# A change to a kernel

A Trainium2 kernel in raw Bass. Each change is traced through the code before it is run; then its result is given, and at the end why.

## The inputs

From the reference program:

~~~python
D_MODEL = 1024
BATCH = 1
SEQ = 512
DEPTH = 2
GRID_W = 64
CTX_LEN = 256
N_MIXERS = 2
N_MLA = (DEPTH + 1) // 2
N_HYENA = DEPTH // 2
MLA_HEADS = 16
QK_NOPE = 64
QK_ROPE = 32
QK_DIM = QK_NOPE + QK_ROPE
V_HEAD = 64
Q_LORA = 512
KV_LORA = 256
ROPE_THETA = 10000.0
Q_BLOCK = 128
HY_BANDS = 16
HY_POS_DIM = 1 + 2 * HY_BANDS
HY_FILTER_HIDDEN = 64
HY_DECAY_SLOW = math.log(100.0) / 1.5
HY_DECAY_FAST = math.log(100.0) / 0.3
HY_FILTER_INIT = 0.02
D_FF = 2816
EPS = 1e-6
F32 = jnp.float32
DEPTH_2 = 1
SSM_WIDTH = D_MODEL // 2
SSM_GROUP_SIZE = 16
SSM_GROUPS = SSM_WIDTH // SSM_GROUP_SIZE
SSM_STATE = 64
DT_MIN = 1e-3
DT_MAX = 1e-1
POOL_WIDTH = D_MODEL // 2
POOL_WINDOWS = (2, 4, 8, 16)
POOL_GROUPS = len(POOL_WINDOWS)
POOL_GROUP = POOL_WIDTH // POOL_GROUPS
N_IN = 2 * SSM_WIDTH + 2 * POOL_WIDTH + 2 * D_MODEL
_drawn_inputs = setup_inputs
def setup_inputs(seed=0):
    out = dict(first_inputs(seed))
    for name, value in second_inputs(seed + 1).items():
        if name != "x":
            out[name + "_2"] = value
    return out
def setup_inputs(seed=0):
    import zlib
    import numpy as np
    out = dict(_drawn_inputs(seed))
    spreads = {}
    factors = {'mla_g_q': 8.0,
     'hy_b_out': 8.0,
     'ffn_conv_b': 2.734,
     'b_in_2': 7.982,
     'ssm_log_dt_2': 45.384,
     'ssm_lam_re_2': 64.0,
     'ssm_lam_im_2': 38.432,
     'ssm_b_re_2': 54.736,
     'ssm_b_im_2': 58.968,
     'ssm_c_re_2': 56.36,
     'ssm_c_im_2': 55.88,
     'ssm_b_glu_2': 54.767}
    for name, (base, spread) in spreads.items():
        noise = np.random.default_rng([zlib.crc32(name.encode()), seed]).standard_normal(out[name].shape)
        drawn = base * np.exp(spread * noise) if base else spread * noise
        out[name] = jnp.asarray(drawn.astype(out[name].dtype))
    for name, factor in factors.items():
        out[name] = (out[name] * factor).astype(out[name].dtype)
    return out
~~~

## The kernel

This version passes the check below. Parts that the changes do not touch are left out, as marked.

~~~python
import math
from contextlib import ExitStack, contextmanager
import numpy as np
import concourse.bass as bass
from concourse import mybir
F32 = mybir.dt.float32
F32R = mybir.dt.float32r
ALU = mybir.AluOpType
ACT = mybir.ActivationFunctionType
AX = mybir.AxisListType
ds = bass.ds
P = 128
D = 1024
L = 512
LC = 256
LK = L + LC
KD = D // P
HEADS = 16
NOPE, ROPE, VH = 64, 32, 64
QL, KVL = 512, 256
DFF = 2816
KF = DFF // P
NUP = 2 * KF
# ... lines 24 to 41 left out
STAGES = [("dq", 4, 8), ("kv", 3, 8), ("head0", 1, 10), ("uv", 2, 8), ("heads", 7, 10), ("wo", 8, 8), ("up0", 44, 8),
# ... lines 43 to 46 left out
HEADS_AT = lambda p: FIRST_TILE["heads"] + p - 1 if p else FIRST_TILE["head0"]
# ... lines 48 to 91 left out
def build(nc, a):
    with ExitStack() as ctx:
# ... lines 94 to 107 left out
        HL = place("HL", [P, KD, L], F32R)
# ... lines 109 to 113 left out
        SC = place("SC", [P, 128], F32)
# ... lines 115 to 117 left out
        RSUM = SC[:, 16:24]
# ... lines 119 to 122 left out
        SL = place("SL", [P, 4, NM], F32)
        PW = place("PW", [P, 2, 4, NM], F32)
        RS = place("RS", [P, 16], F32)
# ... lines 126 to 136 left out
        V = r.put("V", [P, 6, HEADS * VH])
        p_at = r.at
        PR = [r.put(f"PR{i}", [P, 4, LK]) for i in range(2)]
# ... lines 140 to 150 left out
        CQS = [Region(ck_at + 4 * L * i).put(f"CQS{i}", [P, L]) for i in range(4)]
# ... lines 152 to 157 left out
        KPL = [r.put(f"KPL{i}", [P, LK], F32R) for i in range(2)]
# ... lines 159 to 171 left out
        SSQA = r.put("SSQA", [P, LK])
# ... lines 173 to 246 left out
        DROW = r.put("DROW", [1, D])
        assert r.at <= base + 4 * 3 * KD * L
        r = Region(hidl_at + 4 * KF * L)
        WN = [r.put(f"WN{i}", [P, 512]) for i in range(2)]
# ... lines 251 to 255 left out
        UA = r.put("UA", [P, 4, L])
        ZAB = r.put("ZAB", [P, 8, L])
# ... lines 258 to 262 left out
        GAB = r.put("GAB", [P, 16, L])
        PAD = 16
        ub_at = r.at
        UB = r.put("UB", [P, 4, PAD + L])
# ... lines 267 to 290 left out
        HB = SC[:, 104:120]
# ... lines 292 to 300 left out
        PS = ctx.enter_context(nc.psum_tensor("PS", [P, 8, 512], F32))
        def bank(n, w=512):
            return PS[:, n, 0:w]
# ... lines 304 to 309 left out
        tile_hi = sem("tile_hi")
        tile_split = sem("tile_split")
        tile_done = sem("tile_done")
        names = """par_in x_in0 x_in1 ctx_in c_in pack_in fpack_in mk_in0 mk_in1 mk_in2 mk_in3 mod_in0 mod_in1 tab_in
            consts silu_c mod_used mk mk_ev mk_t xadd uvp modx ab stat sqrt nt nh nl xsq fmm fa fsin
            cq_sq sq_add radd latent ckv_ev krot v_ev proj qready kready s_ready smax sexp s_tr pt pv ohi
            olo rcp pnorm resid rsq hin g_in hev hz vp tapmm window pq pqh pql he hs hs_out tv uth utl dft_o hcopy zd inv iev
# ... lines 317 to 319 left out
            half hstat hroot hroot2 hinv hsq2 hdiag hbc hnt hnh hnl rsq2 radd2 xdiag xbc oready dchain achain pchain out_done""".split()
        S = {n: sem("s_" + n) for n in names}
        FROM_ONE = "pt s_tr pv hid ml".split()
        NORMS = ["x0", "ctx", "cq", "ckx", "ckc"]
        NTILES = dict(x0=8, ctx=8, cq=4, ckx=2, ckc=2)
        NINDEX = {n: k for k, n in enumerate(NORMS)}
        NBASE, _n = {}, 0
        for n in NORMS:
            NBASE[n] = _n
            _n += NTILES[n]
        STAT_BANK = dict(x0=4, ctx=6, cq=7, ck=7)
        ROOTS = dict(x0=0, ctx=1, cq=2, ck=3)
        ROOT_AT = dict(x0=slice(0, 4), ctx=slice(4, 6), cq=slice(8, 12), ck=slice(0, 6))
        DIAGONALS = dict(x0=4, ctx=6, cq=10, ck=16)
        FIRST_DIAGONALS, FIRST_SPREADS = 16, 4
        GAIN = dict(x0=lambda k: (AB[:, 0, k:k + 1], AB[:, 1, k:k + 1]),
                    ctx=lambda k: (AB[:, 2, k:k + 1], AB[:, 3, k:k + 1]),
                    cq=lambda k: (par("gq", k), None), ckx=lambda k: (par("gkv", k), None),
# ... lines 338 to 342 left out
            return PS[:, 2 + k % 2, 0:256]
        def running_squares(stage):
            return SSQ[:, :] if stage == "down0" else bank(2)
        TMP_BANKS = dict(x0=(4, 4), ctx=(4, 5), cq=(2, 3), ckx=(2, 3), ckc=(2, 3))
# ... lines 347 to 353 stand in the diff
            return wide(0 if p else 6, LK)
        def half_gain(name, k):
            if name == "n2":
                return GG[:, k:k + 1], None
            return AB[:, 0, k:k + 1], AB[:, 1, k:k + 1]
        OUTS = dict(dq=4, kv=6, uv=12, wo=8, up0=44, down0=8, hyin=24, hyout=8, up1=44, down1=8,
# ... lines 360 to 364 left out
        RBASE = {stage: 10 * n for stage, n in HALVES.values()}
# ... lines 366 to 415 left out
        def pool_hyena(pool, split):
            for j in range(4):
                split("hyin", j)
            with pool.Fori(0, 12) as i:
                for j in range(2):
                    split("hyin", 4 + j, i, 2)
            with pool.Fori(0, 4) as i:
                for j in range(2):
                    split("hyout", j, i, 2)
        def pe_down0(pe, linear, mm3, chunk):
# ... lines 426 to 436 left out
            def filters(i):
# ... lines 438 to 442 left out
                elif i == 2:
# ... lines 444 to 467 left out
        def act_down0(act, squares, load_table):
            def window(n):
                if n >= 2:
                    act.wait_ge(S["pq"], 2 * n - 2)
                act.activation(WN[n % 2][:, :], ADEC[:, 512 * (n // 4):512 * (n // 4) + 512], ACT.Exp,
                               scale=par("tcol", n % 4)).then_inc(S["window"], 1)
            def taps_hi(n):
                if n >= 2:
                    act.wait_ge(tile_done, FILTER_AT[n // 2 - 1] + 1)
                for q, h in enumerate((PH, QH)):
                    act.wait_ge(S["pq"], 2 * n + q + 1)
                    act.copy(h[:, n % 2, :], bank(6 + q)).then_inc(S["pqh"], 1)
            def even_times(c):
                act.wait_ge(tile_done, FILTER_AT[2 * c] + 1)
                for part in range(4):
                    act.copy(HE[:, part, :], bank(2 + part)).then_inc(S["he"], 1)
# ... lines 484 to 489 left out
            act.copy(FW3N[0:HID_F, :], FW3[0:HID_F, :]).then_inc(S["achain"], 1)
            act.activation(FW3N[HID_F:P, :], FW3[HID_F:P, :], ACT.Identity, scale=-1.0).then_inc(S["achain"], 1)
# ... lines 492 to 522 left out
        def dve_down0(dve, link, residual, add_squares, columns):
            def taps(n):
# ... lines 525 to 527 left out
                ins = dve.tensor_tensor(bank(6), bank(6), WN[n % 2][:, :], ALU.mult)
                if k == 0:
                    link(ins)
                    ins = dve.tensor_tensor(PS[0:1, 6, :], PS[0:1, 6, :], DROW[0:1, 512 * c:512 * c + 512], ALU.add)
                ins.then_inc(S["pq"], 1)
# ... lines 533 to 580 left out
        def pe_hyena(pe, linear, first_halves, last_halves, mm3, chunk):
# ... lines 582 to 608 left out
            def back(n):
# ... lines 610 to 613 left out
                elif n >= 4:
                    pe.wait_ge(S["iev"], n - 3)
                for odd in range(2):
                    for m in range(4):
                        f, wave = m // 2, m % 2
                        ins = pe.matmul(PS[:, BACK_BANK[n % 4], 256 * odd:256 * odd + 256],
                                        HS[:, 2 * c + f, 2 * odd + wave, ct * P:(ct + 1) * P],
                                        G[:, 2 * f + wave, 256 * odd:256 * odd + 256], start=m == 0, stop=m == 3)
                ins.then_inc(S["inv"], 1)
# ... lines 623 to 668 left out
        BACK_BANK = (0, 1, 6, 7)
# ... lines 670 to 672 left out
        def act_hyena(act, norm_tail, squares, squares_half, load_table):
            def taken(n):
# ... lines 675 to 681 left out
                for edge, lo, hi in ((0, 1, L - 1), (1, 0, 1), (2, L - 1, L)):
                    ins = act.activation(z[:, lo:hi], src[:, lo:hi], ACT.Identity, scale=par("hcw", 24 + col),
                                         bias=HBC[:, edge, col:col + 1])
                ins.then_inc(S["hev"], 1)
            def values_hi(n):
# ... lines 687 to 689 left out
                act.copy(UTH[:, n % 4, :], bank(6 + n % 2)).then_inc(S["uth"], 1)
            def odd_spectrum(i):
                act.wait_ge(S["dft_o"], i + 1)
                for b, to in ((4, AO), (5, BO)):
                    act.copy(to[:, :], bank(b)).then_inc(S["hcopy"], 1)
            def y_hi(n):
                act.wait_ge(S["iev"], n + 1)
                act.copy(HH[:, n, :], X1[:, n, :]).then_inc(S["yhi"], 1)
# ... lines 698 to 720 left out
            for n in range(19, 23):
                taken(n)
                for k in (2 * (n - 19), 2 * (n - 19) + 1):
                    act.activation(X[:, k, :], X[:, k, :], ACT.Identity, bias=GG[:, k:k + 1], scale=1.0)
# ... lines 725 to 1031 left out
        def clear(act, block):
            act.activation(block, IDENT[:, 0:1].to_broadcast([P, block.shape[1]]), ACT.Identity, scale=0.0
                           ).then_inc(S["zero"], 1)
        def act_drives(act, n):
            if n < 4:
                clear(act, BBD[:, n // 2, 2 * (n % 2):2 * (n % 2) + 2, :, :].rearrange("p s m c -> p (s m c)"))
            if n in (6, 7):
# ... lines 1039 to 1041 left out
                for g in range(2):
                    r = row_half(g)
                    act.copy(BBD[r, part, 0, :, GC * g:GC * g + GC], BC[r, part, :, :]).then_inc(S["bb0"], 1)
# ... lines 1045 to 1047 left out
            if n in (12, 13):
                for k in range(4):
# ... lines 1050 to 1053 left out
                    act.copy(STG[k][:, :], bank(2 + k)).then_inc(S["bt_ev"], 1)
                    act.wait_ge(S["bt_ev"], c + 1)
                    act.dma_start(d_bt[:, c, :], STG[k][:, :]).then_inc(S["bt_out"], 16)
        def act_reads(act, n):
# ... lines 1058 to 1061 left out
            if n in (2, 3):
# ... lines 1063 to 1065 left out
                for g in range(2):
                    r = row_half(g)
                    act.activation(CBD[part][r, 0, :, GC * g:GC * g + GC], SCC[r, part, :, :], ACT.Identity,
                                   scale=-1.0 if part else 1.0).then_inc(S["cb0"], 1)
# ... lines 1070 to 1082 left out
        def waves(act, c):
# ... lines 1084 to 1090 left out
            act.activation(s[:, :], PHA[:, :], ACT.Sin, scale=math.pi).then_inc(S["wv"], 1)
            act.wait_ge(S["wv"], 4 * c + 2)
            act.activation(PHA[:, :], PHB[:, :], ACT.Sin, bias=SC[:, 6:7], scale=-math.pi).then_inc(S["wv"], 1)
            act.activation(co[:, :], PHB[:, :], ACT.Sin, bias=SC[:, 6:7], scale=-TWO_PI).then_inc(S["wv"], 1)
# ... lines 1095 to 1122 left out
        def sp_second(sp, ring):
# ... lines 1124 to 1139 left out
            for st, w in (("zab", "wzab"), ("ga", "wga")):
                with sp.Fori(0, 4) as i:
                    for j in range(2):
                        ring(st, a[w], j, i, 2)
# ... lines 1144 to 1152 left out
        def pool_second(pool, split):
            for st, n in (("in2a", 8), ("zab", 8), ("ga", 8), ("poolw", 1), ("glu", 4), ("gb", 8), ("branch", 8),
                          ("out2", 8)):
                for j in range(n):
                    split(st, j)
        def pe_second(pe, linear, first_halves, last_halves, mm3, chunk):
# ... lines 1159 to 1227 left out
                    pe.wait_ge(S["ybf"], j - 1)
                for k in range(4):
                    m = mm3(bank(GLU_BANK[j]), *chunk(place_of(t), k), YH[:, k, :], YL[:, k, :], k == 0, k == 3)
                m.then_inc(tile_done, 1)
            t = FIRST_TILE["gb"]
# ... lines 1233 to 1239 stand in the diff
            m.then_inc(tile_done, 1)
            for j in range(1, 8):
                fill("gb", j, 24 + j)
            def branches(j, i=0, per=0):
# ... lines 1244 to 1264 left out
        def act_second(act, norm_tail, squares, squares_half, load_table):
            norm_tail("n2")
            def fill(f, stage, j):
                act.wait_ge(tile_done, FIRST_TILE[stage] + j + 1)
                src = bank(first_bank(f))
                if f < 4:
                    ins = act.activation(UA[:, f, :], src, ACT.Identity, bias=par("bin2", f), scale=1.0)
                elif f < 8:
                    ins = act.activation(UB[:, f - 4, PAD:PAD + L], src, ACT.Identity, bias=par("bin2", f + 4), scale=1.0)
                elif f < 16:
                    ins = act.activation(ZAB[:, f - 8, :], src, ACT.Silu,
                                         bias=par("bin2", f - 4 if f < 12 else f), scale=1.0)
                else:
                    ins = act.activation(GAB[:, f - 16, :], src, ACT.Tanh, bias=HB[:, f - 16:f - 15], scale=0.5)
                ins.then_inc(S["p2ev"], 1)
            def pooled_hi(g):
                act.wait_ge(S["pool"], g + 1)
                act.copy(PLH[:, g, :], TY[g % 2][:, :]).then_inc(S["plh"], 1)
# ... lines 1283 to 1294 left out
            for j in range(8):
# ... lines 1296 to 1298 left out
                if j == 4:
                    ssm_out(1)
                    for k in range(4):
                        act.wait_ge(S["gel"], k + 1)
                        act.copy(YH[:, k, :], UA[:, k, :]).then_inc(S["yh"], 1)
            for g in range(4):
                act.wait_ge(S["ybf"], g + 1)
                act.copy(PLH[:, g, :], TY[g % 2][:, :]).then_inc(S["ybh"], 1)
            for j in range(4):
                act.wait_ge(tile_done, FIRST_TILE["glu"] + j + 1)
                act.activation(TS[j][:, :], bank(GLU_BANK[j]), ACT.Tanh, bias=HBG[:, j:j + 1],
                               scale=0.5).then_inc(S["sg"], 1)
            for j in range(4):
# ... lines 1312 to 1315 left out
                act.copy(YAH[:, j, :], TS[j][:, :]).then_inc(S["yah"], 1)
            for j in range(1, 8):
                fill(24 + j, "gb", j)
            with act.Fori(0, 4) as i:
                for j in range(2):
                    act.wait_ge(S["mrg"], i * 2 + (j + 1))
                    act.copy(MH[:, ds(i * 2 + j, 1), :].rearrange("p a n -> p (a n)"), TY[j][:, :]
# ... lines 1323 to 1332 left out
        def dve_second(dve, norm_halves, half_scale, link, add_squares, add_squares_half):
# ... lines 1334 to 1358 left out
            def scan(hh):
                for w in (WA, WB):
                    for mm in range(4):
                        for i2 in range(2):
                            m = 4 * (2 * hh + i2) + mm
                            ins = dve.tensor_tensor_scan(w[:, mm, i2, :], SL[:, 0, m:m + 1].to_broadcast([P, NC5]),
                                                         w[:, mm, i2, :], 0.0, ALU.mult, ALU.add)
                    link(ins)
# ... lines 1367 to 1506 left out
        def _(sp):
# ... lines 1508 to 1531 left out
            ring("dq", a["wdq"], 0)
# ... lines 1533 to 1536 left out
            ring("dq", a["wdq"], 1)
            for c in range(3, 5):
                mod_weights(c)
            ring("dq", a["wdq"], 2)
# ... lines 1541 to 1543 left out
            ring("dq", a["wdq"], 3)
            mod_weights(7)
            sp.dma_start(CTX[:, :, :], a["ctx"]).then_inc(S["ctx_in"], 16)
            for j in range(3):
                ring("kv", a["wdkv"], j)
            ring("head0", a["whead0"], 0)
            for j in range(2):
                ring("uv", a["wuv"], j)
# ... lines 1552 to 1610 left out
        def _(pool):
            pool.memset(ONES[:, :], 1.0).then_inc(S["pchain"], 1)
            pool.memset(SC[:, 0:1], EPS).then_inc(S["pchain"], 1)
            pool.memset(IDENT[:, :], 0.0).then_inc(S["pchain"], 1)
            for k, name in enumerate(FROM_ONE):
                pool.memset(SC[:, 32 + k:33 + k], 0.0).then_inc(S[name], 1)
            pool.wait_ge(S["pchain"], 3)
            pool.affine_select(out=IDENT[:, :], in_=IDENT[:, :], compare_op=ALU.not_equal, fill=1.0,
                               base=0, pattern=[[-1, P]], channel_multiplier=1).then_inc(S["consts"], 1)
            def split_at(t, n, i=0, per=0):
# ... lines 1621 to 1624 left out
                elif t - 1 in OWN_PLACE or t - 2 in OWN_PLACE:
                    pool.wait_ge(tile_done, t - 2)
                elif t >= 2 and t not in OWN_PLACE:
                    pool.wait_ge(tile_done, i * per + (t - 1))
                pool.wait_ge(tile_loaded[t % 2], i * (8 * per) + 16 * (t // 2 + 1))
                if t == FIRST_TILE["gb"]:
# ... lines 1631 to 1637 stand in the diff
                if per:
                    pool.tensor_tensor(SC[0:1, 100:101], ONES[0:1, 0:1], ONES[0:1, 0:1], ALU.add)
                pool.tensor_scalar(WH[s][:, 0:n], raw[:, 0:n], 1.0, 0.0, ALU.mult, ALU.add
                                   ).then_inc(tile_hi, 1)
                pool.wait_ge(tile_hi, i * per + (t + 1))
                pool.tensor_tensor(WL[s][:, 0:n], raw[:, 0:n], WH[s][:, 0:n].bitcast(F32),
# ... lines 1644 to 1654 stand in the diff
                                       ).then_inc(S["pnorm"], 1)
            normalise(0)
            split("heads", 0)
            for p in range(7):
                normalise(2 * p + 1)
                if p < 6:
                    split("heads", 1 + p)
                else:
                    split("wo", 0)
                normalise(2 * p + 2)
            normalise(15)
            split("wo", 1)
            with pool.Fori(0, 3) as i:
                for j in range(2):
                    split("wo", 2 + j, i, 2)
            for l in range(2):
                for j in range(4):
                    split(f"up{l}", j)
                with pool.Fori(0, KF - 2) as i:
                    for j in range(2):
                        split(f"up{l}", 4 + j, i, 2)
                if l == 0:
                    pool_down0(pool, split_at)
                    pool_hyena(pool, split)
                    continue
                with pool.Fori(0, 8) as i:
                    for j in range(2):
                        split(f"down{l}", j, i, 2)
            pool_second(pool, split)
        @block.tensor
        def _(pe):
# ... lines 1686 to 1843 left out
            def query_latent(c, j):
                t = FIRST_TILE["dq"] + c // 2
                if j == 0:
                    pe.wait_ge(tile_split, t + 1)
                    pe.wait_ge(S["nl"], NBASE["x0"] + c + 1)
# ... lines 1849 to 1852 left out
                elif c == KD - 1:
                    m.then_inc(S["latent"], 1)
            def latent_x(j, k0, k1):
                t = FIRST_TILE["kv"] + j
                if k0 == 0:
                    pe.wait_ge(tile_split, t + 1)
                    pe.wait_ge(*((S["ab"], KD), (S["cq_sq"], 1), (S["ckv_ev"], 6))[j])
# ... lines 1860 to 1863 left out
            def latent_ctx(j):
                t = FIRST_TILE["kv"] + j
                pe.wait_ge(*((S["cq_sq"], 2), (S["ckv_ev"], 4), (S["ckv_ev"], 8))[j])
                for k in range(KD):
                    if j == 0:
                        pe.wait_ge(S["nl"], NBASE["ctx"] + k + 1)
# ... lines 1870 to 1905 left out
            stat("ctx", blocks(LC, XSQ[:, 4, 0:LC], XSQ[:, 4, LC:2 * LC]))
            latent_x(0, 4, KD)
            spread("ctx", (6, RTC))
            latent_x(1, 0, 6)
# ... lines 1910 to 1922 stand in the diff
            latent_ctx(2)
            def values(n):
                j, m6 = n // 6, n % 6
# ... lines 1926 to 1933 stand in the diff
                    kh = CKH[:, k, m6 * P:(m6 + 1) * P]
                    kl = CKL[:, k, m6 * P:(m6 + 1) * P]
                    pe.matmul(out, kh, wh, start=k == 0, stop=False)
                    pe.matmul(out, kh, wl, start=False, stop=False)
                    m = pe.matmul(out, kl, wh, start=False, stop=k == 1)
                m.then_inc(*((S["uvp"], 1) if m6 < 5 else (tile_done, 1)))
            def project_keys(p):
                t = HEADS_AT(p)
                b = 0 if p else 6
                if p:
                    pe.wait_ge(S["sexp"], 4 * (2 * p - 1) + 3)
                for c, (lo, hi) in enumerate(((0, L), (L, LK))):
                    if p == 0:
                        pe.wait_ge(S["nl"], NBASE[("ckx", "ckc")[c]] + 2)
# ... lines 1948 to 1951 left out
            def project_query(h, k):
                t = HEADS_AT(h // 2)
                if k == 0:
                    pe.wait_ge(tile_split, t + 1)
                    if h == 2:
                        pe.wait_ge(S["v_ev"], 12)
# ... lines 1958 to 1964 stand in the diff
                    m.then_inc(*((tile_done, 1) if h % 2 else (S["proj"], 1)))
            def score(h, qt):
                hb = h % 2
                if h == 0 and qt == 0:
                    pe.wait_ge(S["krot"], 6)
                if qt == 0:
                    pe.wait_ge(S["qready"], query_at(h) + (2 if hb else 4))
                g = 4 * h + qt
                if g >= 2:
                    pe.wait_ge(S["sexp"], g - 1)
                b = 2 * (qt % 2)
                q = slice(qt * P, (qt + 1) * P)
                for c, (lo, hi) in enumerate(((0, L), (L, LK))):
                    m = mm3(bank(b + c, hi - lo), QRH[:, q], QRL[:, q], KPH[hb][:, lo:hi], KPL[hb][:, lo:hi], True, True)
# ... lines 1979 to 1985 stand in the diff
                                     PR[h % 2][:, qt, kt * P:(kt + 1) * P], IDENT[:, :])
                m.then_inc(S["s_tr"], 1)
            def value(h):
                if h == 0:
                    pe.wait_ge(S["v_ev"], 12)
                if h < 15:
                    pe.wait_ge(S["qready"], query_at(h + 1) + 2)
# ... lines 1993 to 1995 left out
                for kt in range(6):
                    pe.wait_ge(S["pt"], 8 * h + kt + 2)
                    for half in range(2):
                        m = pe.matmul(PS[VH * half:VH * half + VH, 4 + h % 2, 0:256], V[:, kt, v],
                                      PT[:, kt, tok(half)], start=kt == 0, stop=kt == 5)
                m.then_inc(S["pv"], 1)
            def head(h):
                turn(h, 0)
                turn(h, 1)
                for qt in range(4):
                    if h < 15:
                        score(h + 1, qt)
                    if h < 14:
                        project_query(h + 2, qt)
                    turn(h, qt + 2)
                if h < 14 and h % 2 == 0:
                    project_keys(h // 2 + 1)
                value(h)
# ... lines 2014 to 2030 stand in the diff
            for j in range(2):
                linear("wo", j, HH, HL, (S["resid"], 0), heads=j == 0)
            for j in range(2, 6):
                linear("wo", j, HH, HL, (S["resid"], 0))
# ... lines 2035 to 2079 left out
        def _(act):
            def root(name, dn):
# ... lines 2082 to 2087 left out
                act.activation(out, src, ACT.Sqrt, bias=SC[:, 0:1], scale=1.0 / dn).then_inc(S["sqrt"], 1)
            def diagonals(name, dg):
                c = ROOT_AT[name]
                act.wait_ge(S["hinv"], ROOTS[name] + 1)
                for n in range(c.stop - c.start):
                    act.activation(dg[:, P * n:P * n + P], IDENT[:, :], ACT.Identity,
                                   scale=RS[:, c.start + n:c.start + n + 1]).then_inc(S["hdiag"], 1)
            def norm(name, dst, w, shift=0, only=None):
                for k in range(NTILES[name]) if only is None else only:
                    g = NBASE[name] + k
# ... lines 2098 to 2101 left out
                    if bias is None:
                        act.copy(out, src).then_inc(S["nh"], 1)
                    else:
                        act.activation(out, src, ACT.Identity, bias=bias, scale=1.0).then_inc(S["nh"], 1)
# ... lines 2106 to 2109 left out
            act.wait_ge(S["pchain"], 2)
# ... lines 2111 to 2120 left out
            def mod_evict(c):
# ... lines 2122 to 2124 left out
                act.copy(MROW[:, c % 2, :], PS[:, 6, 0:256]).then_inc(S["mk_ev"], 1)
            root("x0", D)
            diagonals("x0", RTA[:, 0:L])
            for c in range(KD):
# ... lines 2129 to 2134 left out
                elif c == 5:
                    load_table(ACT.Sqrt)
                elif c == 6:
# ... lines 2138 to 2143 left out
            def query_input(j):
                if j < 3:
                    act.wait_ge(S["latent"], j + 1)
                else:
                    act.wait_ge(tile_done, FIRST_TILE["dq"] + 4)
                act.copy(C32[:, j, :], bank(j))
                act.activation(CQS[j][:, :], bank(j), ACT.Square).then_inc(S["cq_sq"], 1)
            def key_input(j, lo, hi):
                b = KV_BANK[j, int(lo > 0)]
                if lo == 0:
                    act.wait_ge(S["latent"], 3 + j + 1)
                else:
# ... lines 2156 to 2168 stand in the diff
            root("cq", QL)
            diagonals("cq", SSQA[:, 0:L])
            key_input(1, L, LK)
            norm("cq", CQH, L, only=(0, 1))
            root("ck", KVL)
            diagonals("ck", RTA)
            norm("cq", CQH, L, only=(2, 3))
# ... lines 2176 to 2178 left out
            act.wait_ge(tile_done, FIRST_TILE["kv"] + 3)
            for hb in range(2):
                act.copy(KPH[hb][hi, L:LK], PS[0:P // 2, KV_BANK[2, 1], 0:LC]).then_inc(S["krot"], 1)
            norm("ckc", CKH, LC, shift=L)
            def values(n):
                if n % 6 < 5:
# ... lines 2185 to 2191 stand in the diff
                for hb in range(2):
                    r = slice(NOPE * hb, NOPE * hb + NOPE)
                    act.copy(KPH[hb][0:NOPE, :], keys_wide(p)[r, :]).then_inc(S["kready"], 1)
            def query_hi(h, sem, i=0, per=0):
                act.wait_ge(S["qready"], i * (3 * per) + (query_at(h) + 1))
                act.copy(QRH[:, :], bank(query_bank(h))).then_inc(sem, 1)
            def exponential(h, qt, i=0, per=0):
                if h >= 2:
                    act.wait_ge(S["s_tr"], i * (6 * per) + 6 * (h - 1) + 1)
                c = (4 * h + qt) % 8
                act.wait_ge(S["smax"], i * (4 * per) + (4 * h + qt + 1))
                act.activation(PR[h % 2][:, qt, :], wide(2 * (qt % 2), LK), ACT.Exp, bias=NMX[:, c:c + 1], scale=1.0,
                               accum_out=SUMS[:, c:c + 1]).then_inc(S["sexp"], 1)
            def turn_copy(h, kt, i=0, per=0):
                act.wait_ge(S["s_tr"], i * (6 * per) + (6 * h + kt + 1) + 1)
                if kt == 0:
                    act.wait_ge(S["pv"], i * per + h + 1)
                act.copy(PT[:, kt, :], bank(6 + kt % 2)).then_inc(S["pt"], 1)
            def out_hi(h, i=0, per=0):
                v = slice(VH * (h % 2), VH * (h % 2) + VH)
                act.wait_ge(S["pv"], i * per + (h + 1) + 1)
# ... lines 2213 to 2223 stand in the diff
                    turn_copy(h, kt, i, per)
                    if kt < (4 if h == 14 else 5) and h < 15:
                        exponential(h + 1, kt - 1, i, per)
                if h == 14:
                    exponential(15, 3)
                if h < 14:
                    query_hi(h + 2, S["pt"], i, per)
                if h < 15:
                    normalise(h + 1, i, per)
# ... lines 2233 to 2254 stand in the diff
                    head(h, i, 4)
            for h in range(12, 16):
                head(h)
            def squares(stage, j):
                n = RBASE[stage] // 10
# ... lines 2260 to 2269 left out
            def squares2(j):
                if 2 <= j < 6:
                    act.wait_ge(S["radd2"], j - 1)
                act.activation((bank(3), SQ2[1][:, :], SQ2[0][:, :])[(j > 0) + (j == 6)], X[:, j, :], ACT.Square, scale=par("gfin", j)
                               ).then_inc(S["rsq2"], 1)
            def norm_tail(name):
                stage, n = HALVES[name]
                def last_squares(h):
# ... lines 2278 to 2282 left out
                    if name == "n2":
                        if h == 0:
                            act.wait_ge(S["radd2"], 5)
                        act.activation(SQ2[1][:, tok(h)], X[:, 7, tok(h)], ACT.Square, scale=par("gfin", 7)
                                       ).then_inc(S["rsq2"], 1)
                def root_half(h):
# ... lines 2289 to 2292 left out
                    act.activation(out, src, ACT.Sqrt, bias=SC[:, 0:1], scale=1.0 / D).then_inc(S["hroot"], 1)
                    if name == "n2":
                        act.wait_ge(S["hsq2"], h + 1)
                        act.activation(RS[:, 8 + 2 * h:10 + 2 * h], RS[:, 4 + 2 * h:6 + 2 * h], ACT.Sqrt,
                                       bias=SC[:, 0:1], scale=1.0 / D).then_inc(S["hroot2"], 1)
                def diagonals_half(h):
                    act.wait_ge(S["hinv"], FIRST_SPREADS + 2 * n + h + 1)
                    for b in (2 * h, 2 * h + 1):
                        r = 8 * (name == "n2") + b
                        act.activation(RT[:, P * b:P * b + P], IDENT[:, :], ACT.Identity, scale=RS[:, r:r + 1]
                                       ).then_inc(S["hdiag"], 1)
                def high(k, h):
                    _, bias = half_gain(name, k)
                    act.wait_ge(S["hnt"], 16 * n + 8 * h + k + 1)
                    if bias is None:
                        act.copy(HH[:, k, tok(h)], half_tmp(k, h)).then_inc(S["hnh"], 1)
                    else:
                        act.activation(HH[:, k, tok(h)], half_tmp(k, h), ACT.Identity, bias=bias, scale=1.0
# ... lines 2311 to 2334 left out
            def filter_sines(second):
                act.wait_ge(S["fa"], 2 if second else 1)
                load_table(ACT.Sin)
                if second:
                    act.activation(H2T[HID_F:P, 0:1], ONES[HID_F:P, 0:1], ACT.Identity, scale=0.0).then_inc(S["fsin"], 1)
# ... lines 2340 to 2343 left out
            def ffn_up(l, i, o=0):
                n = KF * l + o
                t = FIRST_TILE[f"up{l}"] + 2 * o
                for half, buf in ((0, ZA), (1, ZG)):
# ... lines 2348 to 2351 left out
                    act.activation(buf[:, :], bank(first_bank(2 * o + half)), ACT.Identity,
                                   scale=par_at("fcw", i + (l * 3 * NUP + NUP + KF * half + o)),
# ... lines 2354 to 2370 left out
                act.copy(HIDH[:, ds(i + o, 1), :].rearrange("p a n -> p (a n)"), HID[:, :]
                         ).then_inc(S["hidh"], 1)
            load_table(ACT.Sqrt)
            for j in range(6):
                squares("wo", j)
                if j == 1:
                    act.wait_ge(S["s5d"], 1)
                    act.activation(s5(SN5), s5(AN5), ACT.Sin).then_inc(S["s5a"], 1)
                    act.activation(s5(HS5), s5(AN5), ACT.Sin, scale=0.5).then_inc(S["s5a"], 1)
# ... lines 2380 to 2418 left out
        def _(dve):
            own = Tally(S["dchain"])
            def link(ins):
                v = own.up()
                ins.then_inc(S["dchain"], 1)
                dve.wait_ge(S["dchain"], v)
            def scale(name):
# ... lines 2426 to 2428 left out
            def norm(name, src, dst_h, dst_l, w, shift=0, between=None):
                def low(k):
                    g = NBASE[name] + k
# ... lines 2432 to 2435 left out
                    if bias is None:
                        ins = dve.tensor_tensor(dst_l[:, k, shift:shift + w], t, hi, ALU.subtract)
                    else:
                        ins = dve.scalar_tensor_tensor(dst_l[:, k, shift:shift + w], t, bias, hi, ALU.add,
                                                       ALU.subtract)
                    ins.then_inc(S["nl"], 1)
                dve.wait_ge(S["hbc"], dict(ctx=2, cq=3, ckx=4, ckc=4)[name])
                for k in range(NTILES[name]):
                    g = NBASE[name] + k
                    if g >= 2:
                        dve.wait_ge(S["nl"], g - 1)
# ... lines 2447 to 2470 left out
            def halve(a, n, m):
                f = XSQ[:, a:8, :].rearrange("p a n -> p (a n)")
                ins = dve.tensor_tensor(f[:, 0:n], f[:, 0:n], f[:, n:2 * n], ALU.add)
                if n > m:
                    link(ins)
                    halve(a, n // 2, m)
                else:
                    ins.then_inc(S["xadd"], 1)
# ... lines 2479 to 2486 left out
            def scaled(c):
                if c:
                    dve.wait_ge(S["nl"], c)
# ... lines 2490 to 2492 left out
            def low(c):
                dve.wait_ge(S["nh"], c + 1)
                dve.scalar_tensor_tensor(HL[:, c, :], bank(4), AB[:, 1, c:c + 1], HH[:, c, :].bitcast(F32), ALU.add,
                                         ALU.subtract).then_inc(S["nl"], 1)
# ... lines 2497 to 2507 left out
            scale("x0")
# ... lines 2509 to 2517 left out
                    mod_columns(c)
                scaled(c)
                low(c)
            dve.wait_ge(S["xsq"], 5)
# ... lines 2522 to 2535 stand in the diff
            norm("cq", C32, CQH, CQL, L, between=lambda: scale("ck"))
            norm("ckx", CK32, CKH, CKL, L)
            norm("ckc", CK32, CKH, CKL, LC, shift=L)
            def turn_keys():
                hi = slice(P // 2, P)
                dve.wait_ge(S["latent"], 6)
                dve.wait_ge(S["nl"], NBASE["ckc"] + 1)
# ... lines 2543 to 2546 left out
            def turned_keys_lo():
                hi = slice(P // 2, P)
                dve.wait_ge(S["krot"], 5)
                for hb in range(2):
                    dve.tensor_tensor(KPL[hb][hi, 0:L], PS[hi, 2, :], KPH[hb][hi, 0:L].bitcast(F32), ALU.subtract)
                for hb in range(2):
                    ins = dve.tensor_tensor(KPL[hb][hi, L:LK], PS[0:P // 2, KV_BANK[2, 1], 0:LC],
                                            KPH[hb][hi, L:LK].bitcast(F32), ALU.subtract)
                ins.then_inc(S["krot"], 1)
# ... lines 2556 to 2564 left out
            def query(h, i=0, per=0):
                if h % 2:
                    dve.wait_ge(tile_done, i * (per // 2) + (HEADS_AT(h // 2) + 1))
                else:
                    dve.wait_ge(S["proj"], i * per + (h + 1))
                b = bank(query_bank(h))
                dve.tensor_tensor(b, b, QTAB[:, :], ALU.mult).then_inc(S["qready"], 1)
            def query_lo(h, i=0, per=0):
                if h < 2:
                    dve.wait_ge(S["kready"], 1 + 3 * h)
                else:
                    dve.wait_ge(S["pt"], i * (8 * per) + (8 * (h - 2) + 8))
                dve.tensor_tensor(QRL[:, :], bank(query_bank(h)), QRH[:, :].bitcast(F32), ALU.subtract
                                  ).then_inc(S["qready"], 1)
# ... lines 2579 to 2585 stand in the diff
                c = (4 * h + qt) % 8
                dve.wait_ge(S["s_ready"], i * (4 * per) + (4 * h + qt + 1))
                dve.tensor_reduce(NMX[:, c:c + 1], wide(2 * (qt % 2), LK), AX.X, ALU.max, negate=True
                                  ).then_inc(S["smax"], 1)
            def inverse_sum(h, qt, i=0, per=0):
                c = (4 * h + qt) % 8
                dve.wait_ge(S["sexp"], i * (4 * per) + (4 * h + qt + 1))
                dve.reciprocal(RSUM[:, c:c + 1], SUMS[:, c:c + 1]).then_inc(S["rcp"], 1)
# ... lines 2594 to 2601 left out
            def head(h, rows, i=0, per=0):
# ... lines 2603 to 2605 left out
                if h < 15:
                    maximum(h + 1, 0, i, per)
                row(0)
                if h < 15:
                    inverse_sum(h + 1, 0, i, per)
                    for qt in (1, 2):
                        maximum(h + 1, qt, i, per)
                    inverse_sum(h + 1, 1, i, per)
                if h % 2 == 0:
                    row(1)
                if h < 15:
                    maximum(h + 1, 3, i, per)
                    inverse_sum(h + 1, 2, i, per)
                if h < 14:
                    query(h + 2, i, per)
                if h < 15:
                    inverse_sum(h + 1, 3, i, per)
                if h < 14:
                    query_lo(h + 2, i, per)
# ... lines 2625 to 2628 left out
                out_lo(h, i, per)
            def pair(p, i=0, per=0):
                m = 4 * p
                head(2 * p, range(m, m + 2), i, 2 * per)
                head(2 * p + 1, range(m + 2, m + 4), i, 2 * per)
# ... lines 2634 to 2651 stand in the diff
            prepare_angles, prepare_scalars, prepare_drives, prepare_reads, phases, sine = dve_setup(dve, link, reduce_angle)
            pair(6)
            head(14, ())
            prepare_angles()
            head(15, ())
# ... lines 2657 to 2709 left out
            def norm_halves(name, second, middle=None):
# ... lines 2711 to 2719 left out
                def low(k, h):
# ... lines 2721 to 2723 left out
                    if bias is None:
                        ins = dve.tensor_tensor(HL[:, k, tok(h)], half_tmp(k, h), hi, ALU.subtract)
                    else:
                        ins = dve.scalar_tensor_tensor(HL[:, k, tok(h)], half_tmp(k, h), bias, hi, ALU.add,
                                                       ALU.subtract)
                    ins.then_inc(S["hnl"], 1)
# ... lines 2730 to 2758 left out
            def ffn_up(l, i, o=0, first=None):
# ... lines 2760 to 2779 left out
                elif l == 0 and o in (3, 7):
                    filter_reduce(PI_A, PI_B)
                elif l == 0 and o in (4, 8):
# ... lines 2783 to 2964 left out
~~~

## The check

Each version is built for the chip and then run in the instruction-level simulator with its race detector on. The run must end, and the outputs must be finite and agree with the reference within bounds. A version can fail by a data race, a semaphore race, a deadlock, NaN or inf, wrong values, a read of memory that it has not written, or a refusal by the build. The simulator fills memory that was never written with NaN and refuses most reads of bytes that still belong to an earlier tile.

## Change 1, to the kernel above

~~~diff
--- before.py
+++ after.py
@@ -347,7 +347,7 @@
         KV_BANK = {(0, 0): 7, (0, 1): 1, (1, 0): 0, (1, 1): 1, (2, 0): 0, (2, 1): 1}
         RT_BANK = dict(x0=5, ctx=6, cq=5, ckx=6, ckc=7)
         def query_bank(h):
-            return 0 if h == 1 else 4 + (h + 1) % 2
+            return 6 if h == 1 else 4 + (h + 1) % 2
         def query_at(h):
             return 6 * (h // 2) + 4 * (h % 2)
         def keys_wide(p):
@@ -1233,7 +1233,7 @@
             for k in range(KD):
                 if k == 0:
                     pe.wait_ge(S["p2ev"], 23)
-                    pe.wait_ge(S["pchain"], 5)
+                    pe.wait_ge(S["pchain"], 8)
                 if k == 4:
                     pe.wait_ge(tile_split, t + 1)
                 m = mm3(bank(first_bank(24)), *chunk(place_of(t), k), HH[:, k, :], HL[:, k, :], k == 0, k == KD - 1)
@@ -1631,7 +1631,7 @@
                     for c in (slice(0, 512), slice(512, 1024)):
                         ins = pool.tensor_scalar(WH[s][:, c], raw[:, c], 1.0, 0.0, ALU.mult, ALU.add)
                         ins.then_inc(*((tile_hi, 1) if c.start else (S["pchain"], 1)))
-                        pool.wait_ge(*((tile_hi, t + 1) if c.start else (S["pchain"], 4)))
+                        pool.wait_ge(*((tile_hi, t + 1) if c.start else (S["pchain"], 7)))
                         ins = pool.tensor_tensor(WL[s][:, c], raw[:, c], WH[s][:, c].bitcast(F32), ALU.subtract)
                         ins.then_inc(*((tile_split, 1) if c.start else (S["pchain"], 1)))
                     return
@@ -1644,11 +1644,21 @@
                                    ALU.subtract).then_inc(tile_split, 1)
             def split(stage, j, i=0, per=0):
                 split_at(FIRST_TILE[stage] + j, CHUNKS[stage] * P, i, per)
-            for st, n in (("dq", 4), ("kv", 3), ("head0", 1), ("uv", 2)):
+            for st, n in (("dq", 4), ("kv", 2)):
+                for j in range(n):
+                    split(st, j)
+            pool.wait_ge(S["cq_sq"], 4)
+            for j in range(1, 4):
+                pool.tensor_tensor(SSQA[:, 0:L], (CQS[0][:, :] if j == 1 else SSQA[:, 0:L]), CQS[j][:, :], ALU.add
+                                   ).then_inc(S["pchain"], 1)
+                if j < 3:
+                    pool.wait_ge(S["pchain"], 3 + j)
+            split("kv", 2)
+            for st, n in (("head0", 1), ("uv", 2)):
                 for j in range(n):
                     split(st, j)
             def normalise(h):
-                for qt in range(3 if h else 4):
+                for qt in range(3 if h else 2):
                     c = (4 * h + qt) % 8
                     pool.wait_ge(S["rcp"], 4 * h + qt + 1)
                     pool.tensor_scalar(PR[h % 2][:, qt, :], PR[h % 2][:, qt, :], RSUM[:, c:c + 1], None, ALU.mult
@@ -1910,13 +1920,13 @@
             latent_ctx(0)
             latent_x(1, 6, KD)
             pe.wait_ge(S["ckv_ev"], 2)
-            pe.wait_ge(S["sq_add"], 4)
+            pe.wait_ge(S["pchain"], 6)
             stat("cq", blocks(L, SSQA))
             latent_ctx(1)
             spread("cq", (5, SSQA[:, 0:L]))
             latent_x(2, 0, 4)
             pe.wait_ge(S["ckv_ev"], 8)
-            pe.wait_ge(S["sq_add"], 5)
+            pe.wait_ge(S["sq_add"], 1)
             stat("ck", blocks(L, SSQK) + blocks(LC, SSQK[:, L:LK], SQT[:, L:LK]))
             latent_x(2, 4, KD)
             spread("ck", (6, RTA[:, 0:L]), (7, RTC))
@@ -1926,8 +1936,11 @@
                 t = FIRST_TILE["uv"] + j
                 if m6 == 0:
                     pe.wait_ge(tile_split, t + 1)
-                pe.wait_ge(*((S["qready"], 2) if n < 2 else (S["v_ev"], n - 1)))
-                out = bank(4 + (n + 1) % 2)
+                if n == 1:
+                    pe.wait_ge(S["qready"], 2)
+                elif n >= 2:
+                    pe.wait_ge(S["v_ev"], n - 1)
+                out = bank(4 + n % 2)
                 for k in range(2):
                     wh = WH[t % 2][:, 512 * k:512 * k + 512]
                     wl = WL[t % 2][:, 512 * k:512 * k + 512]
@@ -1958,7 +1971,7 @@
                     if h >= 2:
                         pe.wait_ge(S["olo"], 2 * h - 4)
                     else:
-                        pe.wait_ge(*((S["sexp"], 3) if h else (S["nl"], NBASE["cq"] + 4)))
+                        pe.wait_ge(*((S["qready"], 4) if h else (S["nl"], NBASE["cq"] + 4)))
                 m = mm3(bank(query_bank(h)), *chunk(place_of(t), 4 * (h % 2) + k), CQH[:, k, :], CQL[:, k, :],
                         k == 0, k == 3)
                 if k == 3:
@@ -1979,7 +1992,9 @@
                 m.then_inc(S["s_ready"], 1)
             def turn(h, kt):
                 if kt == 0:
-                    pe.wait_ge(S["pnorm"], 3 * h + 4)
+                    pe.wait_ge(S["pnorm"], 3 * h + 2)
+                    if h == 0:
+                        pe.wait_ge(S["kready"], 6)
                 pe.wait_ge(S["pt"], 8 * h + max(kt - 1, 0) + 1)
                 for qt in range(4):
                     m = pe.transpose(PS[:, 6 + kt % 2, qt * P:(qt + 1) * P],
@@ -2014,17 +2029,17 @@
             for k in range(4):
                 project_query(0, k)
             project_keys(0)
-            for n in range(3):
+            for n in range(4):
                 values(n)
             score(0, 0)
-            values(3)
+            values(4)
             score(0, 1)
-            values(4)
-            score(0, 2)
-            score(0, 3)
             for k in range(4):
                 project_query(1, k)
-            for n in range(5, 12):
+            score(0, 2)
+            values(5)
+            score(0, 3)
+            for n in range(6, 12):
                 values(n)
             for h in range(HEADS):
                 head(h)
@@ -2156,13 +2171,11 @@
                     act.wait_ge(tile_done, FIRST_TILE["kv"] + j + 1)
                 act.copy(CK32[:, j, lo:hi], bank(b, hi - lo)).then_inc(S["ckv_ev"], 1)
                 act.activation((SSQK, SQT)[j][:, lo:hi], bank(b, hi - lo), ACT.Square).then_inc(S["ckv_ev"], 1)
-            query_input(0)
-            query_input(1)
+            for j in range(4):
+                query_input(j)
             root("ctx", D)
             diagonals("ctx", RTC)
             norm("ctx", HCH, LC)
-            query_input(2)
-            query_input(3)
             key_input(0, 0, L)
             key_input(0, L, LK)
             key_input(1, 0, L)
@@ -2185,7 +2198,7 @@
                     act.wait_ge(S["uvp"], 5 * (n // 6) + n % 6 + 1)
                 else:
                     act.wait_ge(tile_done, FIRST_TILE["uv"] + n // 6 + 1)
-                act.copy(V[:, n % 6, 512 * (n // 6):512 * (n // 6) + 512], bank(4 + (n + 1) % 2)
+                act.copy(V[:, n % 6, 512 * (n // 6):512 * (n // 6) + 512], bank(4 + n % 2)
                          ).then_inc(S["v_ev"], 1)
             def key_hi(p, i=0, per=0):
                 act.wait_ge(S["proj"], i * (2 * per) + (2 * p + 2))
@@ -2213,11 +2226,11 @@
                 for half in range(2):
                     act.copy(HH[v, ds(i * (per // 2) + h // 2, 1), tok(half)].rearrange("p a n -> p (a n)"),
                              PS[VH * half:VH * half + VH, 4 + h % 2, 0:256]).then_inc(S["ohi"], 1)
-            def normalise(h, i=0, per=0):
-                c = (4 * h + 3) % 8
-                act.wait_ge(S["rcp"], i * (4 * per) + (4 * h + 4))
-                act.activation(PR[h % 2][:, 3, :], PR[h % 2][:, 3, :], ACT.Identity, scale=RSUM[:, c:c + 1]
-                               ).then_inc(S["pt"], 2 if h == 15 else 1)
+            def normalise(h, i=0, per=0, qt=3):
+                c = (4 * h + qt) % 8
+                act.wait_ge(S["rcp"], i * (4 * per) + (4 * h + qt + 1))
+                ins = act.activation(PR[h % 2][:, qt, :], PR[h % 2][:, qt, :], ACT.Identity, scale=RSUM[:, c:c + 1])
+                ins.then_inc(*((S["pt"], 2 if h == 15 else 1) if h or per else (S["kready"], 1)))
             def head(h, i=0, per=0):
                 turn_copy(h, 0, i, per)
                 for kt in range(1, 6):
@@ -2233,22 +2246,24 @@
                 if h < 14 and h % 2 == 0:
                     key_hi(h // 2 + 1, i, per // 2)
                 out_hi(h, i, per)
+            query_hi(0, S["kready"])
+            key_hi(0)
             act.wait_ge(S["krot"], 3)
             for hb in range(2):
                 act.copy(KPH[hb][hi, 0:L], PS[hi, 2, :]).then_inc(S["krot"], 1)
-            query_hi(0, S["kready"])
-            key_hi(0)
             act.wait_ge(S["nl"], NBASE["ckc"] + 2)
-            for n in range(3):
+            for n in range(4):
                 values(n)
             exponential(0, 0)
-            values(3)
+            values(4)
             exponential(0, 1)
-            values(4)
+            query_hi(1, S["kready"])
+            values(5)
             exponential(0, 2)
             exponential(0, 3)
-            query_hi(1, S["kready"])
-            for n in range(5, 12):
+            normalise(0, qt=2)
+            normalise(0)
+            for n in range(6, 12):
                 values(n)
             with act.Fori(0, 3) as i:
                 for h in range(4):
@@ -2522,14 +2537,6 @@
             halve(4, 1024, 512)
             scale("ctx")
             norm("ctx", CTX, HCH, HCL, LC)
-            dve.wait_ge(S["cq_sq"], 4)
-            for j in range(4):
-                if j == 0:
-                    ins = dve.tensor_copy(bank(2), CQS[0][:, :])
-                else:
-                    dve.wait_ge(S["sq_add"], j)
-                    ins = dve.tensor_tensor(SSQA[:, 0:L] if j == 3 else bank(2), bank(2), CQS[j][:, :], ALU.add)
-                ins.then_inc(S["sq_add"], 1)
             dve.wait_ge(S["ckv_ev"], 6)
             dve.tensor_tensor(SSQK[:, 0:L], SSQK[:, 0:L], SQT[:, 0:L], ALU.add).then_inc(S["sq_add"], 1)
             scale("cq")
@@ -2579,7 +2586,7 @@
             def key_lo(p, i=0, per=0):
                 for hb in range(2):
                     r = slice(NOPE * hb, NOPE * hb + NOPE)
-                    dve.wait_ge(S["kready"], i * (2 * per) + (2 * p + 3 + hb if p else 2 + hb))
+                    dve.wait_ge(S["kready"], i * (2 * per) + (2 * p + 5 + hb if p else 2 + hb))
                     dve.tensor_tensor(KPL[hb][0:NOPE, :], keys_wide(p)[r, :], KPH[hb][0:NOPE, :].bitcast(F32),
                                       ALU.subtract).then_inc(S["qready"], 1)
             def maximum(h, qt, i=0, per=0):
@@ -2634,18 +2641,21 @@
                 mod_store(m, 4, i, 4 * per)
                 dve.wait_ge(S["modx"], i * per + (p + 1))
             dve.wait_ge(S["tab_in"], 48)
+            query(0)
             turn_keys()
-            query(0)
+            query_lo(0)
             turned_keys_lo()
-            query_lo(0)
             key_lo(0)
-            for qt in range(4):
-                maximum(0, qt)
-                if qt:
-                    inverse_sum(0, qt - 1)
+            maximum(0, 0)
+            maximum(0, 1)
+            inverse_sum(0, 0)
             query(1)
+            inverse_sum(0, 1)
+            query_lo(1)
+            maximum(0, 2)
+            maximum(0, 3)
+            inverse_sum(0, 2)
             inverse_sum(0, 3)
-            query_lo(1)
             with repeat(dve, 3) as i:
                 pair(0, i, 2)
                 pair(1, i, 2)
~~~

### Trace

1. Hunks in order.
 - `query_bank(1)` goes from 0 to 6.
 - The gb `pchain` thresholds go from 4/5 to 7/8.
 - Pool splits kv 0 and 1, waits `cq_sq` 4, forms the three-step sum of CQS into SSQA on `pchain`, then splits kv 2, head0 and uv. Its `normalise(0)` covers qt 0 and 1.
 - PE waits `pchain` 6 for stat cq and `sq_add` 1 for stat ck. `values` uses `4 + n % 2` with new waits.
 - `project_query(1)` waits `qready` 4. `turn` waits `pnorm` 3h+2, plus `kready` 6 at h=0.
 - PE issue order is now values 0-3, score(0,0), values 4, score(0,1), project_query(1), score(0,2), values 5, score(0,3).
 - ACT runs all four `query_input` calls first, uses the same V banks, and gains `normalise(0)` for qt 2 and 3 on `kready`. `query_hi(0)`/`key_hi(0)` come before the KPH copy, and `query_hi(1)` comes before exponential(0,2).
 - DVE loses its four CQS instructions. `key_lo` uses 2p+5+hb. `query(0)` comes before `turn_keys`, and `query(1)`/`query_lo(1)` come before maximum(0,2).

2. `pchain`. The three setup memsets give 3. The adds give 4, 5, 6, with waits `3 + j` = 4 and 5 between them. PE's 6 is the third add. The gb split then gives 7 (WH first half, waited at 7) and 8 (WL first half), matching PE's 8. All increments come from Pool. The counts agree.

3. Pool adds. The operands are CQS and SSQA, both SBUF, so the PSUM ban on GpSimd in the Trainium skill's GPSIMD reference is not touched. The first add reads CQS[0] and CQS[1] after `cq_sq` 4, so SSQA is written before it is read. The sum keeps its order. What SSQA or CQS 2 and 3 overlay is in left-out lines, so whether the earlier writes meet a live buffer cannot be decided here.

4. Removed DVE block. It carried the `cq_sq` 4 wait and the `sq_add` 1-4 increments. Does DVE still wait before norm cq overwrites banks 2 and 3, which ACT reads in `query_input`? `norm("cq")` waits `hbc` 3, produced by the cq spread, which follows `stat("cq")`. PE issues that after `pchain` 6, hence after `cq_sq` 4. The remaining SSQK add is increment 1 of `sq_add`, and PE waits 1.

5. `kready`. ACT's `query_hi(0)` gives 1, `key_hi(0)` gives 2 and 3, `query_hi(1)` gives 4, and the two normalises give 5 and 6. `query_lo(1)` waits 1+3 = 4. `key_lo(1)` waits 7 and 8, the next two increments. The expression `if h or per` sends only the two prologue calls to `kready`, so `pt` keeps its base of 1 and eight per head. `turn(1, 0)` still asks 9.

6. `pnorm`. Pool gives 2 for head 0 and 3 for each later head. `turn(h, 0)` needs 3h+2: 2, 5, 47 for h = 0, 1, 15. Rows 2 and 3 of PR[0] are covered by `kready` 6.

7. V banks. n=0 uses bank 4 with no new-stage wait. The named ctx temporaries there were finished when `latent_ctx(0)` waited for all eight ctx `nl` values. n=1 uses bank 5, where query 0 lies, and waits `qready` 2, which is `query_lo(0)`; that in turn waited for `kready` 1. n=2 waits `v_ev` 1 and n=11 waits `v_ev` 10, each the eviction of n-2. The ACT copies name the same banks.

8. Bank 6 for query 1. `keys_wide(0)` occupies banks 6 and 7. `qready` reaches 4 after both `key_lo(0)` subtractions, each of which waited for its ACT copy, so `project_query(1)` starts on a released bank. Later `turn(0, 0)` writes bank 6 after `kready` 6. That needs `rcp` 4, whose instruction follows `query_lo(1)` on the strict-FIFO DVE. The PSUM location holds up.

9. `tile_done`. `project_query(1)` is tile 7 and raises the count to 8. values(5) is tile 8 and raises it to 9. DVE `query(1)` waits 8 and ACT values(5) waits 9, so the issue order still matches.

10. Rotated keys. Moving `query(0)` first needs only `proj` 1. ACT's `key_hi(0)` needs `proj` 2, from `project_keys(0)`, which PE issues without waiting for `krot` on the printed lines. The ACT copies then make `krot` 5 and the DVE finishes at 6. No cycle appears.

11. SBUF side of query 1. Can its split land while head 0 is still being scored? `query_hi` executes `act.copy(QRH[:, :], bank(query_bank(h)))` and `query_lo` writes `QRL[:, :]`; neither name carries an h index. `score` reads `QRH[:, q], QRL[:, q]` for every h. Each name is therefore one buffer shared by successive heads.

12. The steady loop puts all four score(h+1, qt) on PE before the last piece of `project_query(h + 2)` signals, so the overwrite follows the reads there. The old prologue likewise placed `project_query(1)` after score(0,3).

13. New prologue by hand. PE issues score(0,1) and then `project_query(1)`, whose last matmul raises `tile_done` to 8. Only afterwards come score(0,2), reading columns 256-383 of QRH/QRL, and score(0,3), reading 384-511. DVE `query(1)` waits `tile_done` 8 and raises `qready` to 5. ACT `query_hi(1)` waits just `qready >= 5` and overwrites all of QRH. DVE `query_lo(1)` waits `kready` 4 and overwrites all of QRL.

14. Does another wait hold the writers back? On ACT, `query_hi(1)` follows exponential(0, 1), which needs `smax` 2 and so only score(0,1). `exponential(0, 2)` stands after it. On DVE, `query_lo(1)` stands before `maximum(0, 2)`, the first wait for score(0,2). No printed wait in either chain names `s_ready` 3 or 4.

15. Does PE finish first by some wait of its own? score(0,2) asks `sexp` 1. values(5) asks `v_ev` 4, score(0,3) asks `sexp` 2, and neither waits for or precedes the query split through a semaphore. The PE reads and the ACT/DVE writes on QRH and QRL are unordered. Any score(0,2) or score(0,3) that runs late would also multiply head 1's query by head 0's keys.

16. Deadlock on the remainder. ACT values(6) follows `normalise(0)`, which needs `rcp` 4, then `sexp` 4, then score(0,3); PE issues that before values(6). This drains.

17. Weighing. Counts and PSUM banks close. QRH and QRL do not: one copy of each is rewritten for head 1 with two score rows of head 0 still outstanding. The missing ordering exists on every schedule, and a race detector should meet it before any output comparison. Wrong values would be the secondary symptom. The forecast is a data race between score(0,2)/score(0,3) and the query 1 split.

Verdict before the run: it fails with a data race (chance of passing: 4 in 100).

### Result

The version failed with a data race.

~~~text
RaceCondition: Single-core race (core 0)
WRITE(QRH_76) without proper synchronization with prior op READ(QRH_76) which is PE instruction #477, but this WRITE is only synchronized with PE instructions through #472.
Prior Instruction I-2352 :  PE Matmult out=[dt.float32@PS_set+512:[[4096, 128], [1, 256]]] in=[dt.float32r@KPL0_96_set+512:[[768, 128], [1, 256]], dt.float32r@QRH_76_set+256:[[512, 128], [1, 128]]] start_tensor_calc=False stop_tensor_calc=False tile_size=(128, 128) tile_position=(0, 0) 
Current Instruction I-9589 : ACT TensorCopy wait:S[s_qready]>=5 out=[dt.float32r@QRH_76_set:[[512, 128], [1, 512]]] in=[dt.float32@PS_set+3072:[[4096, 128], [1, 512]]]  update:S[s_kready]++1
~~~

## Trying a fix

Steps 13 to 15 found this: PE #477, with `QRH_76` offset 256, is `score(0, 2)`; ACT I-9589, waiting `s_qready` 5, is `query_hi(1)`, synchronized through #472 only. Both its copy and `query_lo(1)` must follow `score(0, 3)`; `query_lo(1)` must also precede `inverse_sum(0, 3)`, guarding bank 6.

~~~diff
--- before.py
+++ after.py
@@ -2258,8 +2258,8 @@
             values(4)
             exponential(0, 1)
-            query_hi(1, S["kready"])
             values(5)
             exponential(0, 2)
             exponential(0, 3)
+            query_hi(1, S["kready"])
             normalise(0, qt=2)
             normalise(0)
@@ -2652,8 +2652,8 @@
             query(1)
             inverse_sum(0, 1)
-            query_lo(1)
             maximum(0, 2)
             maximum(0, 3)
             inverse_sum(0, 2)
+            query_lo(1)
             inverse_sum(0, 3)
             with repeat(dve, 3) as i:
~~~

`exponential(0, 3)` needs `smax` 4, hence `s_ready` 4, so both split writes now follow the last head 0 score. `kready` keeps 4 for the copy and 5, 6 for the normalises. `rcp` 4 still follows `query_lo(1)`, so `turn(0, 0)` cannot overwrite bank 6 early. No wait cycle appears: `query(1)`, `values(5)` and score rows 2 and 3 need nothing moved later. The remaining risk is a later fault in the head loop or in left-out lines. Chance of passing: 87 in 100.

The patched version passed the check.

The run confirms the cure (the patched version was not run on a chip). `project_query(1)` and `query(1)` stay early; the split's overlap with scores 2 and 3 is given up. The ACT and DVE moves were not run singly. "must also precede `inverse_sum(0, 3)`" is too strong: a `qready` 6 wait in `turn(0, 0)` would guard bank 6 as well.

## Why change 1 failed

The rule, from the message, is that a write needs synchronization with the prior read. Before the change, PE issued `project_query(1)` after `score(0, 3)`, so `tile_done` 8 put both split writes behind all four scores of head 0. A chip is exposed too (not run): the Trainium skill's architecture overview calls unsynced concurrent access to the same memory a real hazard.

The trace in hindsight. The forecast was right. Step 13 decided it, with 11 naming the shared buffers and 14 showing that no wait covers scores 2 and 3.

A side claim in step 10 is false: that `query(0)` "needs only `proj` 1". `dve.wait_ge(S["tab_in"], 48)` stands just ahead of it as well. The verdict does not depend on this.

Step 3 left the overlays of CQS and SSQA open. Step 4 took the producer of `hbc`, and step 10 that of `proj` 2, from left-out lines. The patched version keeps all of these and passes in the simulator, which closes the doubts there but not for the chip. The QRL half of the finding is named by no message; the patched version orders it too.

To carry over. When work for the next step is moved ahead of remaining reads for the current one, find the single-copy buffers that it leads to being rewritten, and check that each write is ordered after the last read of the old contents, by its own wait or by one earlier in its chain; a wait for the new data alone need not give that order.
